# A change to a kernel

A Trainium2 kernel in Tile. Each change is traced through the code before it is run; then its result is given, and at the end why.

## The inputs

From the reference program:

~~~python
D_MODEL = 1024
BATCH = 1
SEQ = 512
DEPTH = 1
DEC_BATCH = 8
DEC_SEQ = 1
PAST_LEN = 4096
PAGE_SIZE = 128
HEAD_DIM = 64
N_HEADS_A = 16
N_KV_A = 2
GROUP_A = N_HEADS_A // N_KV_A
WINDOW_A = 128
DILATED_PAIRS = ((128, 1), (512, 4), (2048, 16))
N_GROUPS_B = 3
HEADS_PER_GROUP_B = 4
SPAN = 128
BLOCK = 128
D_FF = ((8 * D_MODEL + 2) // 3 + 255) // 256 * 256
ROPE_THETA = 10000.0
NORM_EPS = 1e-6
NEG_INF = -1e30
Q_A_WIDTH = N_HEADS_A * HEAD_DIM
KV_A_WIDTH = N_KV_A * HEAD_DIM
B_WIDTH = N_GROUPS_B * HEADS_PER_GROUP_B * HEAD_DIM
OUT_B_WIDTH = HEADS_PER_GROUP_B * HEAD_DIM
N_IN = Q_A_WIDTH + 2 * KV_A_WIDTH + 3 * B_WIDTH + 2 * D_MODEL
kernel_name = "gated_swa_sink_dilated_hybrid_step"
_drawn_inputs = setup_inputs
def setup_inputs(seed: int = 0) -> dict:
    key = jax.random.key(seed)
    ks = jax.random.split(key, 16)
    f32 = jnp.float32
    la = min(WINDOW_A, PAST_LEN)
    lb = [min(w, PAST_LEN) for (w, _) in DILATED_PAIRS]
    nrm = jax.random.normal
    return {
        "x_prompt": nrm(ks[0], (BATCH, SEQ, D_MODEL), f32),
        "x_sample": nrm(ks[1], (DEC_BATCH, DEC_SEQ, D_MODEL), f32),
        "cache_a_kv": nrm(ks[2], (DEPTH, DEC_BATCH, la, 2, N_KV_A, HEAD_DIM), f32),
        "cache_b1_kv": nrm(ks[3], (DEPTH, DEC_BATCH, lb[0], 2, HEADS_PER_GROUP_B, HEAD_DIM), f32),
        "cache_b2_kv": nrm(ks[4], (DEPTH, DEC_BATCH, lb[1], 2, HEADS_PER_GROUP_B, HEAD_DIM), f32),
        "cache_b3_kv": nrm(ks[5], (DEPTH, DEC_BATCH, lb[2], 2, HEADS_PER_GROUP_B, HEAD_DIM), f32),
        "norm1_g": 1.0 + 0.02 * nrm(ks[6], (DEPTH, D_MODEL), f32),
        "w_in": nrm(ks[7], (DEPTH, D_MODEL, N_IN), f32) * D_MODEL ** -0.5,
        "sinks": 0.5 * nrm(ks[8], (DEPTH, N_HEADS_A), f32),
        "w_pa": nrm(ks[9], (DEPTH, Q_A_WIDTH, D_MODEL), f32) * Q_A_WIDTH ** -0.5,
        "w_pb": nrm(ks[10], (DEPTH, OUT_B_WIDTH, D_MODEL), f32) * OUT_B_WIDTH ** -0.5,
        "w_o": nrm(ks[11], (DEPTH, D_MODEL, D_MODEL), f32) * D_MODEL ** -0.5,
        "norm2_g": 1.0 + 0.02 * nrm(ks[12], (DEPTH, D_MODEL), f32),
        "w_gu": nrm(ks[13], (DEPTH, D_MODEL, 2 * D_FF), f32) * D_MODEL ** -0.5,
        "w_down": nrm(ks[14], (DEPTH, D_FF, D_MODEL), f32) * D_FF ** -0.5,
        "final_norm_g": 1.0 + 0.02 * nrm(ks[15], (D_MODEL,), f32),
    }
def setup_inputs(seed=0):
    import zlib
    import numpy as np
    out = dict(_drawn_inputs(seed))
    spreads = {}
    factors = {'norm1_g': 2.737, 'sinks': 8.0, 'norm2_g': 3.936, 'final_norm_g': 2.832}
    for name, (base, spread) in spreads.items():
        noise = np.random.default_rng([zlib.crc32(name.encode()), seed]).standard_normal(out[name].shape)
        drawn = base * np.exp(spread * noise) if base else spread * noise
        out[name] = __import__('jax').numpy.asarray(drawn.astype(out[name].dtype))
    for name, factor in factors.items():
        out[name] = (out[name] * factor).astype(out[name].dtype)
    return out
~~~

## The kernel

This version passes the check below. Parts that the changes do not touch are left out, as marked.

~~~python
import math
from contextlib import ExitStack
from itertools import chain
import concourse.bass as bass
import concourse.tile as tile
from concourse import mybir
from concourse.masks import make_identity
F32 = mybir.dt.float32
F32R = mybir.dt.float32r
BF16 = mybir.dt.bfloat16
AF = mybir.ActivationFunctionType
ALU = mybir.AluOpType
AX = mybir.AxisListType
P = 128
D = 1024
NK = 8
NS = 8
NP = 512
# ... lines 19 to 24 stand in the diff
EPS = 1e-6
NEG = -1e30
SC = HD ** -0.5
C_KA, C_VA, C_QB, C_KB, C_VB, C_GA, C_GB = 1024, 1152, 1280, 2048, 2816, 3584, 4608
DIL = (1, 4, 16)
SWAP = [i ^ 1 for i in range(32)]
FB = (0.5, 0.7, 0.6, 1.0, 7.0, 3.0, 1.2)
FA2 = 0.6
FA = 0.6
COPY_FROM = 44
COPY_RATE = (0.2, 0.65)
NWO = 5
WUA = 1
NORM_AT = ((0, 0), (1, 0))
NPTA = 3
NQS = 3
NPA = 4
GAHEAD = 6
TAX = (4, 5)
LATER = 7
XCOPY = ("avav", "aaaa")
SQ = "vavaa"
AFT = (7, 7, 7, 7)
# ... lines 48 to 53 stand in the diff
    nc = tc.nc
    PSUM = bass.MemoryType.PSUM
    caches_b = (cache_b1, cache_b2, cache_b3)
    win = w_in[0]
    root = ExitStack()
    base = root.enter_context(tc.tile_pool(name="base", bufs=1, side="left"))
    wp = root.enter_context(tc.tile_pool(name="wp", bufs=2, side="left"))
    hm = root.enter_context(tc.tile_pool(name="hm", bufs=2, side="left"))
    work = root.enter_context(tc.tile_pool(name="work", bufs=2, side="left"))
    dram = root.enter_context(tc.tile_pool(name="dram", bufs=1, space=bass.MemoryType.DRAM))
    early = ExitStack()
    ep = early.enter_context(tc.tile_pool(name="ep", bufs=1, side="left"))
    apsum = ExitStack()
    mm = root.enter_context(tc.tile_pool(name="mm", bufs=2, space=PSUM))
    ps_s = apsum.enter_context(tc.tile_pool(name="ps_s", bufs=2, space=PSUM))
    ps_t = apsum.enter_context(tc.tile_pool(name="ps_t", bufs=1, space=PSUM))
    ps_o = apsum.enter_context(tc.tile_pool(name="ps_o", bufs=1, space=PSUM))
    ident = base.tile([P, P], F32, name="ident")
    make_identity(nc, ident)
# ... lines 73 to 75 left out
    nc.scalar.activation(nhalf, ones[:, 0:1], AF.Copy, scale=-0.5)
    epst = base.tile([P, 1], F32, name="epst")
    nc.vector.memset(epst, EPS)
    g2 = base.tile([P, NK], F32, name="g2")
    copies = []
    for b in range(NS):
        copies.append((o_sa[0, b, 0:127], cache_a[0, b, 1:128]))
        copies.append((o_sb1[0, b, 0:127], cache_b1[0, b, 1:128]))
        for r in range(0, 511, 256):
            e = min(r + 256, 511)
            copies.append((o_sb2[0, b, r:e], cache_b2[0, b, r + 1:e + 1]))
        for r in range(0, 2047, 512):
            e = min(r + 512, 2047)
            copies.append((o_sb3[0, b, r:e], cache_b3[0, b, r + 1:e + 1]))
    copies.reverse()
    due = [0.0]
    def issue_copy(after, n):
        due[0] += n
        with tc.issue_after(after.ins):
            while due[0] >= 1.0 and copies:
                due[0] -= 1.0
                o, i = copies.pop()
                nc.scalar.dma_start(o.rearrange("r a h d -> r (a h d)"), i.rearrange("r a h d -> r (a h d)"))
    last_load = [None]
    def load_plain(src, kc):
        def go(name):
            raw = wp.tile([P, NK, P], F32, tag="raw", name="raw_" + name, bufs=RAW)
            last_load[0] = nc.sync.dma_start(raw[:, :kc], src.rearrange("(k p) n -> p k n", p=P)).ins
            return raw
        return go
    def load_pa(m):
        def go(name):
            raw = wp.tile([P, NK, P], F32, tag="raw", name="raw_" + name, bufs=RAW)
            for kv in range(2):
                nc.sync.dma_start(raw[64 * kv:64 * kv + 64], wpa_v[kv, :, :, P * m:P * m + P])
            return raw
        return go
    pools = {}
    def split_plain(raws, kc, name, pool=wp, bufs=2):
        raw = raws[0]
        hi = pool.tile([P, NK, P], F32R, tag="whi", name="whi_" + name, bufs=bufs)
        lo = pool.tile([P, NK, P], F32R, tag="wlo", name="wlo_" + name, bufs=bufs)
        a = nc.scalar.activation(hi[:, :kc], raw[:, :kc], AF.Copy)
        nc.vector.tensor_tensor(lo[:, :kc], raw[:, :kc], hi[:, :kc].bitcast(F32), op=ALU.subtract)
# ... lines 120 to 127 stand in the diff
            lo = wp.tile([P, NK, P], F32R, tag="wlo", name="wlo_" + name, bufs=2)
            for h, c0 in enumerate(cols):
                raw = raws[h % len(raws)]
                iv = raw[:, :, c0:c0 + 64].rearrange("p k (h d) -> p k h d", h=2)
                hv = hi[:, :, 64 * h:64 * h + 64].rearrange("p k (d h) -> p k h d", h=2)
                lv = lo[:, :, 64 * h:64 * h + 64].rearrange("p k (d h) -> p k h d", h=2)
                a = nc.scalar.activation(hv, iv, AF.Copy)
                (nc.gpsimd if name in POOLW else nc.vector).tensor_tensor(lv, iv, hv.bitcast(F32), op=ALU.subtract)
            return hi, lo, a
        return go
    RAW = 3
    wpa_v = w_pa[0].rearrange("(k c d) n -> k d c n", k=2, d=HD)
    jobs = []
    def cols_of(src, c0):
        return src[:, c0:c0 + P]
    for i in range(6):
        jobs.append((f"qb{i}", NK, [load_plain(cols_of(win, C_QB + P * i), NK)], split_rope([0, 64])))
    for i in range(6):
        jobs.append((f"kb{i}", NK, [load_plain(cols_of(win, C_KB + P * i), NK)], split_rope([0, 64])))
    for i in range(6):
        jobs.append((f"vb{i}", NK, [load_plain(cols_of(win, C_VB + P * i), NK)], split_plain))
    jobs.append(("ka", NK, [load_plain(cols_of(win, C_KA), NK)], split_rope([0, 64])))
    jobs.append(("va", NK, [load_plain(cols_of(win, C_VA), NK)], split_plain))
    for i in range(4):
        jobs.append((f"qa{2 * i}", NK, [load_plain(cols_of(win, P * i), NK), load_plain(cols_of(win, 512 + P * i), NK)],
                     split_rope([0, 0])))
        jobs.append((f"qa{2 * i + 1}", NK, None, split_rope([64, 64])))
    gate = lambda i: (f"ga{i}", NK, [load_plain(cols_of(win, C_GA + P * i), NK)], split_plain)
    for i in range(4):
        jobs.append(gate(i))
    for i in range(NK):
        jobs.append((f"gb{i}", NK, [load_plain(cols_of(win, C_GB + P * i), NK)], split_plain))
    for i in range(NK):
        jobs.append((f"pb{i}", 2, [load_plain(cols_of(w_pb[0], P * i), 2)], split_plain))
    for i in range(4, GAHEAD):
        jobs.append(gate(i))
    for i in range(NK):
        jobs.append((f"pa{i}", NK, [load_pa(i)], split_plain))
        if i + GAHEAD < NK:
# ... lines 167 to 179 stand in the diff
    def load_to(n):
        while n_load[0] < min(n, len(jobs)):
            name, kc, loads, _ = jobs[n_load[0]]
            raws[n_load[0]] = [ld(f"{name}_{e}") for e, ld in enumerate(loads)] if loads else raws[n_load[0] - 1]
            n_load[0] += 1
    def split_to(n):
        while n_split[0] < min(n, len(jobs)):
            i = n_split[0]
            name, kc, _, sp = jobs[i]
            load_to(i + 2)
            hi, lo, a = sp(raws.pop(i), kc, name)
            issue_copy(a, COPY_RATE[0 if i < COPY_FROM else 1])
            ready[i] = (hi, lo)
            n_split[0] += 1
    def weights(name, ahead=1):
        n = order[name]
        split_to(n + 1)
        load_to(n + 4)
        split_to(n + 1 + ahead)
        return ready.pop(n)
    later = []
    def run_later():
        while later:
            later.pop(0)()
    def project_steps(ps, w, kc, xh, xl, k0=0, first=True, last=True, hs=(0, 1), spans=None):
        hi, lo = w
        sls = [slice(*e) for e in (spans or [SPAN[h] for h in hs])]
        for k in range(kc):
            st, en = first and k == 0, last and k == kc - 1
            for i, sl in enumerate(sls):
                nc.tensor.matmul(ps[i], hi[:, k], xh[:, k0 + k, sl], start=st, stop=False)
                nc.tensor.matmul(ps[i], hi[:, k], xl[:, k0 + k, sl], start=False, stop=False)
            for i, sl in enumerate(sls):
                last_mm[0] = nc.tensor.matmul(ps[i], lo[:, k], xh[:, k0 + k, sl], start=False, stop=en).ins
            if k == min(LATER, kc - 1):
                run_later()
            yield 0.333 * len(hs)
    def project(*a, **k):
        for _ in project_steps(*a, **k):
            pass
# ... lines 220 to 235 left out
    def mm_tile(name):
        t = mm.tile([P, 1024], F32, tag="mm", name=name)
        return t, (t[:, 256:512], t[:, 512:776]), t[:, 256:776]
    h_hi = hm.tile([P, NK, T], F32R, tag="hm", name="h_hi")
    h_lo = hm.tile([P, NK, T], F32R, tag="hm", name="h_lo")
# ... lines 241 to 249 left out
    n1 = n1ctx.enter_context(tc.tile_pool(name="n1", bufs=1, side="right"))
# ... lines 251 to 254 left out
    g1 = n1.tile([P, NK], F32, name="g1")
# ... lines 256 to 271 left out
    def norm_square(j):
        c0, n, _ = blocks[j]
        if SQ[j] == "v":
            sq = n1.tile([P, D], F32, tag="sqv", name=f"sq{j}")
            nc.vector.tensor_tensor_reduce(out=sq[:n], in0=xts[j][:n], in1=xts[j][:n], scale=1.0, scalar=0.0,
                                           op0=ALU.mult, op1=ALU.add, accum_out=st[:n, j:j + 1])
        else:
            sq = n1.tile([P, D], F32, tag="sqa", name=f"sq{j}")
            nc.scalar.activation(sq[:n], xts[j][:n], AF.Square, accum_out=st[:n, j:j + 1])
    def norm_roots():
        nc.vector.tensor_scalar(st[:, 5:10], st[:, 0:5], 1.0 / D, EPS, op0=ALU.mult, op1=ALU.add)
        nc.gpsimd.tensor_tensor(st[:, 10:15], st[:, 5:10], nhalf.to_broadcast([P, 5]), op=ALU.pow)
        for j in range(5):
            n = blocks[j][1]
            dg = n1.tile([P, P], F32, tag="dgx", name=f"dgx{j}", bufs=5)
# ... lines 287 to 293 left out
    def half_x(h):
        sl = slice(256 * h, 256 * h + 256)
# ... lines 296 to 301 left out
        for i in range(4):
# ... lines 303 to 308 left out
            dst = x_t[:, 2 * i:2 * i + 2, sl]
# ... lines 310 to 313 left out
    def sample_x():
# ... lines 315 to 318 left out
        hs = n1.tile([P, NK, NS], F32, name="hs")
# ... lines 320 to 322 left out
    def norm_spread():
        for js in ((0, 1, 2, 3), (4,)):
            c0, c1 = blocks[js[0]][0], blocks[js[-1]][0] + blocks[js[-1]][1]
            bc = bank_of(f"spr{js[0]}")
            for i, j in enumerate(js):
                c, n, _ = blocks[j]
# ... lines 329 to 332 left out
    st = n1.tile([P, 15], F32, name="st")
    nc.vector.memset(st, 1.0)
    gt = mm.tile([P, 1024], F32, tag="mm", name="g1t")
# ... lines 336 to 359 left out
    def rope(ps2, dst, name, blocked=False):
        roped.add(name)
        z = work.tile([P, T], F32, tag="z", name="z_" + name)
        zs = work.tile([P, T], F32, tag="zs", name="zs_" + name)
# ... lines 364 to 366 left out
        nc.vector.tensor_tensor(zs, zs, sin, op=ALU.mult)
# ... lines 368 to 380 left out
            zr = work.tile([P, T], F32, tag="zs", name="zr_" + name)
# ... lines 382 to 391 left out
        tp = ps_t.tile([P, 512], F32, tag="t", name="tt_" + name)
# ... lines 393 to 398 left out
    bw = bmix.enter_context(tc.tile_pool(name="bw", bufs=2, side="right"))
    bs = bmix.enter_context(tc.tile_pool(name="bs", bufs=1, side="right"))
# ... lines 401 to 422 left out
        sl = slice(pr * P, pr * P + P)
# ... lines 424 to 448 left out
        kc = bs.tile([P, 4, 256], F32, tag="kvc", name=f"kc{g}{b0}", bufs=3)
# ... lines 450 to 455 left out
        nc.gpsimd.tensor_tensor(kc, kc, qc, op=ALU.mult)
# ... lines 457 to 483 left out
        tp = ps_t.tile([P, 512], F32, tag="t", name="tps")
# ... lines 485 to 540 left out
        _, pst, ps2 = mm_tile(f"psqb{ch}")
# ... lines 542 to 562 left out
        _, pst, ps2 = mm_tile(f"pskb{ch}")
# ... lines 564 to 572 left out
        _, pst, ps2 = mm_tile(f"psvb{ch}")
# ... lines 574 to 587 left out
        def go():
            tv = to_tokens(z, QORD, "va")
            nc.scalar.activation(va, tv, AF.Copy)
            tv = to_tokens(ka, [384], "ka")
            nc.vector.tensor_copy(nat(ka_l), unperm(tv[:, 0]))
            ts_ = ps_s.tile([P, 512], F32, tag="s", name="vsa")
            nc.tensor.transpose(ts_[:NS, :P], z[:, NP:], ident)
            nc.tensor.transpose(ts_[:NS, P:2 * P], ka[:, NP:], ident)
            nc.vector.tensor_copy(kva_s[:, 1], ts_[:NS, :P])
            nc.vector.tensor_copy(nat(kva_s[:, 0]), unperm(ts_[:NS, P:2 * P]))
            nc.gpsimd.dma_start(o_pa[0, 0, :, 0].rearrange("t h d -> t (h d)"), ka_l)
            nc.gpsimd.dma_start(o_pa[0, 0, :, 1].rearrange("t h d -> t (h d)"), va[:, 3])
            nc.gpsimd.dma_start(o_sa[0, :, 127].rearrange("b a h d -> b a (h d)"), kva_s)
# ... lines 601 to 605 left out
        _, pst, ps2 = mm_tile(f"psga{m}")
# ... lines 607 to 612 left out
        nc.scalar.activation(ta, ta, AF.Tanh, scale=0.5)
# ... lines 614 to 616 left out
        _, pst, ps2 = mm_tile("pska")
# ... lines 618 to 620 left out
        _, pst, ps2 = mm_tile("psva")
# ... lines 622 to 702 left out
    units = [(pr, c) for pr in range(2) for c in range(4)]
# ... lines 704 to 728 left out
    aw = amix.enter_context(tc.tile_pool(name="aw", bufs=2, side="right"))
# ... lines 730 to 756 left out
    def a_scores(qd, j, kv):
        m0 = 128 if j == 0 else 0
        rows = slice(64 * kv, 64 * kv + 64)
        h0 = kv * 8 + qd * 4
# ... lines 761 to 767 left out
        st = aw.tile([P, 6, 4], F32, tag="sta", name=f"sta{qd}{j}{kv}", bufs=3)
        for i2 in range(2):
# ... lines 770 to 775 left out
            for e in range(2):
                i = 2 * i2 + e
                nc.vector.tensor_tensor_reduce(out=p[:, i, m0:], in0=s[:, 256 * e + m0:256 * e + 256], in1=mask_a[:, m0:],
                                               scale=1.0, scalar=NEG, op0=ALU.add, op1=ALU.max, accum_out=st[:, 0, i:i + 1])
# ... lines 780 to 789 left out
    def a_values(qd, j, ps):
        rel = (1,) if j == 0 else (0, 1)
        pts_ = {}
        for r in rel:
            for kv in range(2):
                tp = ps_t.tile([P, 512], F32, tag="t", name=f"ta{qd}{j}{kv}{r}")
# ... lines 796 to 822 left out
    def a_sample():
# ... lines 824 to 833 left out
        for b4 in range(2):
            tp = ps_t.tile([P, 512], F32, tag="t", name=f"tka{b4}")
# ... lines 836 to 866 left out
        tp = ps_t.tile([P, 512], F32, tag="t", name="tpsa")
# ... lines 868 to 880 left out
        for kv in range(2):
            rows = slice(64 * kv, 64 * kv + 64)
            nc.scalar.activation(oa_hi[rows, :, NP:], pov[rows, :, :, kv], AF.Copy)
            nc.vector.tensor_tensor(oa_lo[rows, :, NP:], pov[rows, :, :, kv], oa_hi[rows, :, NP:].bitcast(F32), op=ALU.subtract)
    samp = a_sample()
    prev = None
    for unit in [(qd, j) for qd in range(2) for j in range(4)] + [None]:
        sg_ = both_scores(*unit) if unit else None
        vg_ = a_values(*prev) if prev else None
        ps = None
        while sg_ is not None or vg_ is not None:
            if sg_ is not None:
                done, ps = advance(sg_)
                sg_ = None if done else sg_
            fill(FA)
            if vg_ is not None:
                done, _ = advance(vg_)
                vg_ = None if done else vg_
            fill(FA2)
        prev = (*unit, ps) if unit else None
        next(samp, None)
    for _ in samp:
        pass
    fill(1e9)
    run_later()
    amix.close()
    apsum.close()
    xr = root.enter_context(tc.tile_pool(name="xr", bufs=1, side="right"))
    x2 = xr.tile([P, NK, T], F32, name="x2")
    lps = root.enter_context(tc.tile_pool(name="lps", bufs=4, space=PSUM))
    lw = root.enter_context(tc.tile_pool(name="lw", bufs=2, side="right"))
    nc.sync.dma_start(x2, x_spill)
    mid = ExitStack()
    mp = mid.enter_context(tc.tile_pool(name="mp", bufs=1, side="right"))
    m_hi = mp.tile([P, NK, T], F32R, name="m_hi")
    m_lo = mp.tile([P, NK, T], F32R, name="m_lo")
    for m in range(NK):
        w = weights(f"pa{m}")
        _, pst, ps2 = mm_tile(f"pspa{m}")
        project(pst, w, NK, oa_hi, oa_lo)
        ta = tas.pop(m)
        nc.vector.scalar_tensor_tensor(ta, ta, 1.0, ps2, op0=ALU.add, op1=ALU.mult)
        nc.vector.tensor_tensor(ta, ta, tb[:, m], op=ALU.add)
        nc.scalar.activation(m_hi[:, m], ta, AF.Copy, scale=0.5)
        nc.vector.scalar_tensor_tensor(m_lo[:, m], ta, 0.5, m_hi[:, m].bitcast(F32), op0=ALU.mult, op1=ALU.subtract)
        if m + GAHEAD < NK:
            for _ in gate_a(m + GAHEAD):
# ... lines 928 to 949 stand in the diff
            summed[h] = (a.ins, v.ins)
# ... lines 951 to 1053 stand in the diff
        dst = y_p[0, t0:t0 + P * w].rearrange("(b p) d -> p b d", p=P)
# ... lines 1055 to 1061 stand in the diff
    def emit(js):
        n, w = tok[js[0]][1], len(js)
        st = fin.tile([P, 2, 2], F32, name=f"fst{js[0]}")
        nc.vector.tensor_reduce(out=st[:n, 0, :w], in_=ssq[:n, js[0]:js[0] + w], op=ALU.add, axis=AX.X)
        nc.vector.tensor_scalar(st[:n, 0, :w], st[:n, 0, :w], 1.0 / D, EPS, op0=ALU.mult, op1=ALU.add)
        nc.gpsimd.tensor_tensor(st[:n, 1, :w], st[:n, 0, :w], nhalf[:n].to_broadcast([n, w]), op=ALU.pow)
        dst, src = put(js, st[:, 1], D)
        nc.scalar.dma_start(dst[:, :, 512:], src[:, :, 512:])
    LAST = ((3, 0, P), (4, P, P), (0, 2 * P, NS))
    fpart = fin.tile([P, 9], F32, name="fpart")
# ... lines 1072 to 1128 stand in the diff
        nc.scalar.dma_start(o.rearrange("r a h d -> r (a h d)"), i.rearrange("r a h d -> r (a h d)"))
    root.close()
_INS = ["x_prompt", "x_sample", "cache_a_kv", "cache_b1_kv", "cache_b2_kv", "cache_b3_kv", "norm1_g", "w_in", "sinks",
        "w_pa", "w_pb", "w_o", "norm2_g", "w_gu", "w_down", "final_norm_g"]
_OUTS = [(1, 512, 1024), (8, 1, 1024), (1, 1, 128, 2, 2, 64), (1, 1, 128, 2, 4, 64), (1, 1, 512, 2, 4, 64), (1, 1, 512, 2, 4, 64),
         (1, 8, 128, 2, 2, 64), (1, 8, 128, 2, 4, 64), (1, 8, 512, 2, 4, 64), (1, 8, 2048, 2, 4, 64)]
def _constants():
    import numpy as np
    f = np.float32
    half = HD // 2
    inv = f(1.0) / np.power(10000.0, np.arange(half) / half).astype(f)
    pos = np.concatenate([np.arange(NP, dtype=f), np.full(NS, 4096.0, f)])
    r = np.arange(P) % HD
    ang = (pos[None, :] * inv[r // 2][:, None]).astype(f)
    sgn = np.where(r % 2 == 0, -1.0, 1.0).astype(f)
    cos, sin = np.cos(ang).astype(f), (np.sin(ang) * sgn[:, None]).astype(f)
    q = np.arange(P)[:, None]
    k = np.arange(P)[None, :]
    mask_a = np.concatenate([np.where(k >= q, 0.0, NEG), np.where(k <= q, 0.0, NEG)], 1).astype(f)
    mask_b = np.full((P, 4, 512), NEG, f)
    r2 = np.arange(256)[None, :]
    for c in range(4):
        t = 4 * q + c
        i = q // 32
        key = 128 * np.maximum(i - 1, 0) + r2
        ok = (key <= t) & (key >= t - 128)
        mask_b[:, c, :256] = np.where(ok, 0.0, NEG)
        mask_b[:, c, 256:384] = np.where(k <= q, 0.0, NEG)
        mask_b[:, c, 384:] = np.where((k <= q) & ((q - k) % 4 == 0), 0.0, NEG)
    mask_r = (np.arange(P)[:, None] // 16 == np.arange(NS)[None, :]).astype(f)
    return {"k_cos": cos, "k_sin": sin, "k_mask_a": mask_a, "k_mask_b": mask_b, "k_mask_r": mask_r}
def kernel(**inputs):
    import numpy as np
# ... lines 1162 to 1165 left out
    feeds = {f"in_{n}": np.ascontiguousarray(inputs[n]) for n in _INS}
    feeds.update(_constants())
    for name, a in feeds.items():
        arrays[name] = a
        args.append(nc.dram_tensor(name, a.shape, mybir.dt.from_np(a.dtype), kind="ExternalInput").ap())
    for i, shape in enumerate(_OUTS):
        args.append(nc.dram_tensor(f"out_{i}", shape, F32, kind="ExternalOutput").ap())
# ... lines 1173 to 1176 left out
~~~

## The check

Each version is built for the chip and then run in the instruction-level simulator with its race detector on. The run must end, and the outputs must be finite and agree with the reference within bounds. A version can fail by a data race, a semaphore race, a deadlock, NaN or inf, wrong values, a read of memory that it has not written, or a refusal by the build. The simulator fills memory that was never written with NaN and refuses most reads of bytes that still belong to an earlier tile. Tile gives a tile its slot at its first write; tiles of one tag take their slots in the order in which the code first writes them, while other ready work may be reordered; a deadlock over slots is found when the kernel is built.

## Change 1, to the kernel above

~~~diff
--- before.py
+++ after.py
@@ -19,6 +19,8 @@
 T = NS + NP
 HT = 264
 SPAN = ((0, 256), (256, T))
+HH = T // 2
+SPAN2 = ((0, HH), (HH, T))
 HD = 64
 DFF = 2816
 NF = DFF // P
@@ -48,6 +50,9 @@
 LOADS = 'w142w3cw'
 ORDERED = 1
 POOLW = ("qb0", "qb1")
+NCL = 2
+NLA = 4
+STEP_RATE = 0.2
 def trunk_kernel(tc, x_prompt, x_sample, cache_a, cache_b1, cache_b2, cache_b3, norm1_g, w_in, sinks,
                  w_pa, w_pb, w_o, norm2_g, w_gu, w_down, final_g, cos_d, sin_d, mask_a_d, mask_b_d, mask_r_d,
                  y_p, y_s, o_pa, o_pb1, o_pb2, o_pb3, o_sa, o_sb1, o_sb2, o_sb3):
@@ -120,8 +125,12 @@
         return hi, lo, a
     def split_wo(raws, kc, name):
         return split_plain(raws, kc, name, pools["wo"], NWO)
-    def split_ff(raws, kc, name):
-        return split_plain(raws, kc, name, pools["ff"], 2)
+    def split_cl(raws, kc, name):
+        raw, wt = raws[0], pools["cl"]
+        e = 2 * int(name[2:])
+        a = nc.scalar.activation(wt[:, e], raw, AF.Copy)
+        nc.vector.tensor_tensor(wt[:, e + 1], raw, wt[:, e].bitcast(F32), op=ALU.subtract)
+        return wt[:, e], wt[:, e + 1], a
     def split_rope(cols):
         def go(raws, kc, name):
             hi = wp.tile([P, NK, P], F32R, tag="whi", name="whi_" + name, bufs=2)
@@ -167,13 +176,9 @@
             jobs.append(gate(i + GAHEAD))
     for i in range(NK):
         jobs.append((f"wo{i}", NK, [load_plain(cols_of(w_o[0], P * i), NK)], split_plain if i < NK - NWO else split_wo))
-    for i in range(NF):
+    for i in range(NCL):
         jobs.append((f"wg{i}", NK, [load_plain(cols_of(w_gu[0], P * i), NK)], split_plain))
-        jobs.append((f"wu{i}", NK, [load_plain(cols_of(w_gu[0], DFF + P * i), NK)], split_ff))
-    for i in range(NK):
-        for k0 in (0, 8, 16):
-            kc = min(8, NF - k0)
-            jobs.append((f"wd{i}_{k0}", kc, [load_plain(w_down[0, k0 * P:(k0 + kc) * P, P * i:P * i + P], kc)], split_ff if (i * 3 + k0 // 8) % 2 else split_plain))
+        jobs.append((f"wu{i}", NK, [load_plain(cols_of(w_gu[0], DFF + P * i), NK)], split_cl))
     order = {j[0]: n for n, j in enumerate(jobs)}
     n_load, n_split = [0], [0]
     raws, ready = {}, {}
@@ -928,22 +933,26 @@
                 pass
     late.close()
     early.close()
-    def bank(name, h):
-        t = lps.tile([P, 512], F32, tag="b", name=name)
-        return t[:, :SPAN[h][1] - SPAN[h][0]]
+    def bank(name):
+        return lps.tile([P, 512], F32, tag="b", name=name)[:, :HH]
+    def banks(name):
+        t = mm.tile([P, 1024], F32, tag="mm", name=name)
+        return t[:, :HH], t[:, 512:512 + HH]
     turns = [0]
-    def pair(name, kind=None):
+    def pair(name):
         turns[0] += 1
-        if (kind or "mb"[turns[0] % 2]) == "m":
-            return mm_tile(name)[1]
-        return [bank(f"{name}{h}", h) for h in range(2)]
+        if turns[0] % 2 == 0:
+            return banks(name)
+        return [bank(f"{name}{h}") for h in range(2)]
     pools["wo"] = mid.enter_context(tc.tile_pool(name="wop", bufs=NWO, side="right"))
-    accs = [lw.tile([P, SPAN[h][1] - SPAN[h][0]], F32, tag=f"acc{h}", name=f"acc{h}", bufs=1) for h in range(2)]
+    nw = mid.enter_context(tc.tile_pool(name="nw", bufs=2, side="right"))
+    op2 = root.enter_context(tc.tile_pool(name="op2", bufs=2, side="left"))
+    accs = [nw.tile([P, HH], F32, tag=f"acc{h}", name=f"acc{h}", bufs=1) for h in range(2)]
     summed = {}
     def residual(m, h, pso):
-        sl = slice(*SPAN[h])
+        sl = slice(*SPAN2[h])
         nc.vector.tensor_tensor(x2[:, m, sl], x2[:, m, sl], pso, op=ALU.add)
-        sq = accs[h] if m == 0 else work.tile([P, HT], F32, tag="z", name=f"sqo{h}{m}")[:, :SPAN[h][1] - SPAN[h][0]]
+        sq = accs[h] if m == 0 else work.tile([P, HT], F32, tag="z", name=f"sqo{h}{m}")[:, :HH]
         a = nc.scalar.activation(sq, x2[:, m, sl], AF.Square)
         if m:
             v = nc.vector.tensor_tensor(accs[h], accs[h], sq, op=ALU.add)
@@ -951,103 +960,270 @@
     for m in range(NK - NWO):
         w = weights(f"wo{m}")
         psos = pair(f"pso{m}")
-        project(psos, w, NK, m_hi, m_lo)
+        project(psos, w, NK, m_hi, m_lo, spans=SPAN2)
         for h in range(2):
             residual(m, h, psos[h])
     wos = {}
-    h2_hi = hm.tile([P, NK, T], F32R, tag="hm", name="h2_hi")
-    h2_lo = hm.tile([P, NK, T], F32R, tag="hm", name="h2_lo")
+    QOF = {(0, 0): 0, (1, 0): 1, (1, 1): 2, (0, 1): 3}
+    hq = op2.tile([P, 4, 4, HH], F32, tag="opT", name="hq")
+    hb_hi = hm.tile([P, 4, 4, HH], F32R, tag="hm", name="hb_hi")
+    hb_lo = hm.tile([P, 4, 4, HH], F32R, tag="hm", name="hb_lo")
+    pools["cl"] = op2.tile([P, 2 * NCL, NK, P], F32R, tag="opT", name="wcl")
     def norm2(h):
         acc = accs[h]
-        blk = ((0, P), (P, P), (2 * P, NS))[:2 + h]
-        wd = SPAN[h][1] - SPAN[h][0]
-        pn = bank(f"psn{h}", h)
+        blk = ((0, P), (P, P), (2 * P, HH - 2 * P))
+        pn = bank(f"psn{h}")
         for i, (c, n) in enumerate(blk):
             nc.tensor.matmul(pn[:n, i:i + 1], acc[:, c:c + n], ones[:, 0:1], start=(i == 0), stop=True, skip_group_check=True)
-        rt = lw.tile([P, 6], F32, tag="rt", name=f"rt{h}")
+        rt = nw.tile([P, 6], F32, tag="rt", name=f"rt{h}")
         nc.vector.memset(rt, 1.0)
         for i, (c, n) in enumerate(blk):
             nc.vector.tensor_scalar(rt[:n, i:i + 1], pn[:n, i:i + 1], 1.0 / D, EPS, op0=ALU.mult, op1=ALU.add)
         nc.gpsimd.tensor_tensor(rt[:, 3:6], rt[:, 0:3], nhalf.to_broadcast([P, 3]), op=ALU.pow)
         yield
-        bc = bank(f"psr{h}", h)
+        bc = bank(f"psr{h}")
         for i, (c, n) in enumerate(blk):
-            dg = lw.tile([P, P], F32, tag="dg", name=f"dg{h}{i}", bufs=3)
+            dg = nw.tile([P, P], F32, tag="dg", name=f"dg{h}{i}", bufs=3)
             nc.vector.tensor_scalar_mul(dg[:n, :n], ident[:n, :n], rt[:n, 3 + i:4 + i])
             nc.tensor.matmul(bc[:, c:c + n], ones[:n, :], dg[:n, :n], start=(i == 0), stop=True, skip_group_check=True)
-        sl = slice(*SPAN[h])
+        sl = slice(*SPAN2[h])
         for m in range(NK):
-            hf = work.tile([P, HT], F32, tag="zs", name=f"h2f{h}{m}")[:, :wd]
-            nc.vector.scalar_tensor_tensor(hf, x2[:, m, sl], g2[:, m:m + 1], bc, op0=ALU.mult, op1=ALU.mult)
-            nc.scalar.activation(h2_hi[:, m, sl], hf, AF.Copy)
-            (nc.gpsimd if h == 0 and m % 2 else nc.vector).tensor_tensor(h2_lo[:, m, sl], hf, h2_hi[:, m, sl].bitcast(F32), op=ALU.subtract)
+            q, i = QOF[m % 2, h], m // 2
+            nc.vector.scalar_tensor_tensor(hq[:, q, i], x2[:, m, sl], g2[:, m:m + 1], bc, op0=ALU.mult, op1=ALU.mult)
+            nc.scalar.activation(hb_hi[:, q, i], hq[:, q, i], AF.Copy)
+            (nc.gpsimd if h == 0 and m % 2 else nc.vector).tensor_tensor(hb_lo[:, q, i], hq[:, q, i], hb_hi[:, q, i].bitcast(F32), op=ALU.subtract)
     norms = [norm2(h) for h in range(2)]
     for h in range(2):
         for m in range(NK - NWO, NK):
             if h == 0:
                 wos[m] = weights(f"wo{m}")
-            pso = mm_tile(f"pso{m}")[1][h] if m % 2 else bank(f"pso{m}{h}", h)
-            project((pso,), wos[m], NK, m_hi, m_lo, hs=(h,))
+            pso = banks(f"pso{m}")[h] if m % 2 else bank(f"pso{m}{h}")
+            project((pso,), wos[m], NK, m_hi, m_lo, hs=(h,), spans=SPAN2[h:h + 1])
             residual(m, h, pso)
             if h == 1 and m == NK - NWO:
                 next(norms[0])
             if h == 1 and m == NK - NWO + 1:
                 next(norms[0], None)
-    mid.close()
-    gp = root.enter_context(tc.tile_pool(name="gp", bufs=1, side="left"))
-    g_hi = gp.tile([P, NF, T], F32R, name="g_hi")
-    g_lo = gp.tile([P, NF, T], F32R, name="g_lo")
-    ffp = root.enter_context(tc.tile_pool(name="ffp", bufs=2, side="left"))
-    pools["ff"] = ffp
-    def gated(m, h, pg, pu):
-        sl = slice(*SPAN[h])
-        sg = work.tile([P, HT], F32, tag="z", name=f"sg{m}{h}")[:, :SPAN[h][1] - SPAN[h][0]]
-        nc.scalar.activation(sg, pg, AF.Silu)
-        nc.vector.tensor_tensor(sg, sg, pu, op=ALU.mult)
-        nc.scalar.activation(g_hi[:, m, sl], sg, AF.Copy)
-        nc.vector.tensor_tensor(g_lo[:, m, sl], sg, g_hi[:, m, sl].bitcast(F32), op=ALU.subtract)
+    gq = {}
+    def new_gq(i):
+        gq[i] = op2.tile([P, 4, HH], F32, tag="gq", name=f"gq{i}")
+    def project_q(ps, w, h):
+        hi, lo = w
+        for k in range(NK):
+            q, i = QOF[k % 2, h], k // 2
+            nc.tensor.matmul(ps, hi[:, k], hb_hi[:, q, i], start=k == 0, stop=False)
+            nc.tensor.matmul(ps, hi[:, k], hb_lo[:, q, i], start=False, stop=False)
+            nc.tensor.matmul(ps, lo[:, k], hb_hi[:, q, i], start=False, stop=k == NK - 1)
+    new_gq(0)
     wgu = []
-    for m in range(2):
+    for m in range(NCL):
         with tc.issue_after(summed[1][0]) if m + 1 > WUA else ExitStack(), tc.issue_after(summed[1][1]) if m + 1 > WUA else ExitStack():
             wgu.append((weights(f"wg{m}"), weights(f"wu{m}")))
-    for h in range(2):
-        for m in range(2):
-            pg, pu = mm_tile(f"psg{m}{h}")[1][h], bank(f"psu{m}{h}", h)
-            project((pg,), wgu[m][0], NK, h2_hi, h2_lo, hs=(h,))
-            if h == 0 and (m, 0) in NORM_AT:
-                next(norms[1], None)
-            project((pu,), wgu[m][1], NK, h2_hi, h2_lo, hs=(h,))
-            if h == 0 and (m, 1) in NORM_AT:
-                next(norms[1], None)
-            gated(m, h, pg, pu)
-    for m in range(2, NF):
-        pgs, pus = pair(f"psg{m}", "m"), pair(f"psu{m}", "b")
-        project(pgs, weights(f"wg{m}"), NK, h2_hi, h2_lo)
-        project(pus, weights(f"wu{m}"), NK, h2_hi, h2_lo)
-        for h in range(2):
-            gated(m, h, pgs[h], pus[h])
-    fin = root.enter_context(tc.tile_pool(name="fin", bufs=1, side="left"))
-    ytp = hm.tile([P, 4, D], F32, tag="hm", name="ytp")
-    yts = hm.tile([P, 2, D], F32, tag="hm", name="yts")
-    gf = yts[:, 1]
-    nc.gpsimd.dma_start(gf, final_g.unsqueeze(0).to_broadcast([P, D]))
+    def classical(m, h):
+        pg, pu = banks(f"psg{m}{h}")[h], bank(f"psu{m}{h}")
+        project_q(pg, wgu[m][0], h)
+        if h == 0 and (m, 0) in NORM_AT:
+            next(norms[1], None)
+        project_q(pu, wgu[m][1], h)
+        if h == 0 and (m, 1) in NORM_AT:
+            next(norms[1], None)
+        g = gq[m // 2][:, QOF[m % 2, h]]
+        nc.scalar.activation(g, pg, AF.Silu)
+        nc.vector.tensor_tensor(g, g, pu, op=ALU.mult)
+    for m in range(NCL):
+        classical(m, 0)
+    for _ in norms[1]:
+        pass
+    mid.close()
+    op3 = root.enter_context(tc.tile_pool(name="op3", bufs=2, side="right"))
+    ffp = root.enter_context(tc.tile_pool(name="ffp", bufs=1, side="right"))
+    fin = root.enter_context(tc.tile_pool(name="fin", bufs=1, side="right"))
+    TQ = {"q4": 0, "q5": 1, "q6": 2, "q7": 3}
+    BQ = {"q1": 0, "q2": 1, "q3": 2}
+    trickle = []
+    def sums(b, th, tl, i, engines):
+        t = ffp.tile([P, 4, HH], F32, tag="t", name=f"t{nsum[0]}")
+        nsum[0] += 1
+        def op(e, o, x, y, f):
+            return lambda: engines[e].tensor_tensor(t[:, o], x, y, op=f)
+        return [op(0, 1, b[:, 0], b[:, 3], ALU.subtract), op(1, 3, b[:, 3], b[:, 2], ALU.subtract),
+                op(2, 2, b[:, 2], t[:, 1], ALU.add), op(3, 0, b[:, 1], t[:, 2], ALU.subtract),
+                lambda: nc.scalar.activation(th[:, :, i], t, AF.Copy),
+                lambda: nc.vector.tensor_tensor(tl[:, :, i], t, th[:, :, i].bitcast(F32), op=ALU.subtract)]
+    nsum = [0]
+    ht_hi = op3.tile([P, 4, 4, HH], F32R, tag="opT", name="ht_hi")
+    ht_lo = op3.tile([P, 4, 4, HH], F32R, tag="opT", name="ht_lo")
+    for i in range(4):
+        for f in sums(hq[:, :, i], ht_hi, ht_lo, i, (nc.vector, nc.gpsimd, nc.vector, nc.gpsimd)):
+            f()
+    GROUPS = ((0, 4), (4, 4), (8, 3))
+    ops_of = {"h": (hb_hi, hb_lo, ht_hi, ht_lo)}
+    def group_ops(j):
+        if j not in ops_of:
+            ops_of[j] = (op3.tile([P, 3, 4, HH], F32R, tag="opB", name=f"gb_hi{j}"), op3.tile([P, 3, 4, HH], F32R, tag="opB", name=f"gb_lo{j}"),
+                         (op3 if j == 2 else op2).tile([P, 4, 4, HH], F32R, tag="opT", name=f"gt_hi{j}"),
+                         (op3 if j == 2 else op2).tile([P, 4, 4, HH], F32R, tag="opT", name=f"gt_lo{j}"))
+        return ops_of[j]
+    def split_pair(n):
+        j = min(n // 4, 2)
+        i = n - GROUPS[j][0]
+        b = gq.pop(n)
+        def parts():
+            bh, bl, th, tl = group_ops(j)
+            nc.scalar.activation(bh[:, :, i], b[:, :3], AF.Copy)
+            nc.vector.tensor_tensor(bl[:, :, i], b[:, :3], bh[:, :, i].bitcast(F32), op=ALU.subtract)
+            trickle[:0] = sums(b, th, tl, i, (nc.vector, nc.gpsimd, nc.vector, nc.gpsimd))
+        trickle.append(parts)
+    class Unit:
+        def __init__(self, kind, n, p=0):
+            self.kind, self.n, self.p = kind, n, p
+            self.name = f"u{n}" if kind == "h" else f"d{n}{p}"
+            self.np = 4 if kind == "h" else GROUPS[n][1]
+            self.w = {}
+        def load(self):
+            self.raw = []
+            for e in range(2):
+                if self.kind == "h":
+                    src = cols_of(w_gu[0], e * DFF + P * self.n)
+                else:
+                    k0 = 2 * GROUPS[self.n][0] * P
+                    src = w_down[0, k0:k0 + 2 * self.np * P, P * (2 * self.p + e):P * (2 * self.p + e) + P]
+                pool = ffp if n_raw[0] % 4 == 3 else wp
+                raw = pool.tile([P, NK, P], F32, tag="raw", name=f"raw_{self.name}{e}", bufs=1 if pool is ffp else RAW)
+                n_raw[0] += 1
+                nc.sync.dma_start(raw[:, :2 * self.np], src.rearrange("(k p) n -> p k n", p=P))
+                self.raw.append(raw[:, :2 * self.np].rearrange("p (i e) n -> p e i n", e=2))
+        def prepare(self, q):
+            (a11, a12), (a21, a22) = ((r[:, 0], r[:, 1]) for r in self.raw)
+            if q == "q5":
+                self.s = [ffp.tile([P, 4, P], F32, tag="s", name=f"s{self.name}{e}", bufs=2)[:, :self.np] for e in range(2)]
+                nc.gpsimd.tensor_tensor(self.s[0], a21, a22, op=ALU.add)
+                nc.gpsimd.tensor_tensor(self.s[1], self.s[0], a11, op=ALU.add)
+                nc.gpsimd.tensor_tensor(a21, a11, a21, op=ALU.add)
+            if q == "q3":
+                nc.gpsimd.tensor_tensor(self.s[1], self.s[1], a12, op=ALU.add)
+            src = {"q1": a11, "q2": a12, "q4": a22, "q7": a21}.get(q)
+            if src is None:
+                src = self.s[0 if q == "q5" else 1]
+            e = n_op[0] % 2
+            if e == 0:
+                pool = ffp if n_op[0] // 2 % 3 == 2 else wp
+                n = 1 if pool is ffp else 2
+                op_pair[:] = [pool.tile([P, NK, P], F32R, tag=t, name=f"{t}_{self.name}{q}", bufs=n) for t in ("whi", "wlo")]
+            n_op[0] += 1
+            hi, lo = (t[:, 4 * e:4 * e + self.np] for t in op_pair)
+            a = nc.scalar.activation(hi, src, AF.Copy)
+            nc.vector.tensor_tensor(lo, src, hi.bitcast(F32), op=ALU.subtract)
+            issue_copy(a, STEP_RATE)
+            self.w[q] = (hi, lo)
+        def product(self, q, ps, start):
+            hi, lo = self.w.pop(q)
+            bh, bl, th, tl = ops_of[self.kind if self.kind == "h" else self.n]
+            xh, xl, j = (th, tl, TQ[q]) if q in TQ else (bh, bl, BQ[q])
+            for i in range(self.np):
+                first, end = start and i == 0, i == self.np - 1
+                nc.tensor.matmul(ps, hi[:, i], xh[:, j, i], start=first, stop=False, skip_group_check=True)
+                nc.tensor.matmul(ps, hi[:, i], xl[:, j, i], start=False, stop=False, skip_group_check=True)
+                nc.tensor.matmul(ps, lo[:, i], xh[:, j, i], start=False, stop=end, skip_group_check=True)
+        def run(self, q):
+            tt, sub, add = nc.vector.tensor_tensor, ALU.subtract, ALU.add
+            if q == "q1":
+                self.a, self.e = banks(f"psa_{self.name}")
+                self.zs = work.tile([P, T], F32, tag="zs", name=f"zs{self.name}")
+                self.z = work.tile([P, T], F32, tag="z", name=f"z{self.name}")
+                self.s1, self.u = self.zs[:, :HH], self.zs[:, HH:]
+                self.v, self.c22 = self.z[:, :HH], self.z[:, HH:]
+            if q == "q4":
+                self.f = bank(f"psf_{self.name}")
+            if q == "q6":
+                self.b = bank(f"psb_{self.name}")
+            self.product(q, {"q1": self.a, "q2": self.a, "q3": self.e, "q5": self.e}.get(q, None) if q in ("q1", "q2", "q3", "q5")
+                         else self.f if q == "q4" else self.b, q in ("q1", "q4", "q5", "q6"))
+            if q == "q1":
+                nc.scalar.activation(self.s1, self.a, AF.Copy)
+            if q == "q6":
+                tt(self.v, self.b, self.s1, op=sub)
+            (self.gated if self.kind == "h" else self.down)(q, tt, sub, add)
+        def gated(self, q, tt, sub, add):
+            if q == "q1" and self.n % 2 == 0:
+                new_gq(self.n // 2)
+            g = gq[self.n // 2]
+            g0, g1 = (g[:, QOF[self.n % 2, h]] for h in range(2))
+            if q == "q7":
+                tt(self.u, self.b, self.s1, op=sub)
+                tt(self.c22, self.u, self.e, op=sub)
+                tt(self.u, self.u, self.f, op=add)
+            if q == "q2":
+                nc.scalar.activation(g0, self.a, AF.Silu)
+                nc.gpsimd.tensor_tensor(g0, g0, self.u, op=ALU.mult)
+            if q == "q3":
+                tt(self.v, self.e, self.v, op=sub)
+                nc.scalar.activation(g1, self.v, AF.Silu)
+                nc.gpsimd.tensor_tensor(g1, g1, self.c22, op=ALU.mult)
+                if self.n % 2:
+                    split_pair(self.n // 2)
+        def down(self, q, tt, sub, add):
+            xa, xb = x2[:, 2 * self.p], x2[:, 2 * self.p + 1]
+            h0, h1 = slice(0, HH), slice(HH, T)
+            if q == "q6":
+                nc.gpsimd.tensor_tensor(xa[:, h1], xa[:, h1], self.v, op=sub)
+            if q == "q4":
+                tt(xb[:, h0], xb[:, h0], self.f, op=add)
+            if q == "q7":
+                tt(self.u, self.b, self.s1, op=sub)
+                tt(xb[:, h1], xb[:, h1], self.e, op=sub)
+                xv = xb.rearrange("p (h t) -> p h t", h=2)
+                nc.gpsimd.tensor_tensor(xv, xv, self.u.unsqueeze(1).to_broadcast([P, 2, HH]), op=add)
+            if q == "q2":
+                tt(xa[:, h0], xa[:, h0], self.a, op=add)
+            if q == "q3":
+                tt(xa[:, h1], xa[:, h1], self.e, op=add)
+    n_raw, n_op, op_pair = [0], [0], []
+    units = [Unit("h", n) for n in range(NCL, 9)] + [Unit("d", 0, p) for p in range(4)]
+    units += [Unit("h", n) for n in range(9, 17)] + [Unit("d", 1, p) for p in range(4)]
+    units += [Unit("h", n) for n in range(17, NF)] + [Unit("d", 2, p) for p in range(4)]
+    steps_ = []
+    for n, u in enumerate(units):
+        steps_ += [(u, "q1")] + ([(units[n - 1], "q3")] if n else []) + [(u, q) for q in ("q5", "q6", "q4", "q7", "q2")]
+    steps_.append((units[-1], "q3"))
+    loaded_u, prepared = [0], [0]
+    def load_units(n):
+        while loaded_u[0] < min(n, len(units)):
+            units[loaded_u[0]].load()
+            loaded_u[0] += 1
+    def prepare_to(n):
+        while prepared[0] < min(n, len(steps_)):
+            u, q = steps_[prepared[0]]
+            load_units(units.index(u) + (1 if q in ("q1", "q3", "q5") else 2))
+            u.prepare(q)
+            prepared[0] += 1
+    load_units(1)
+    for m in range(NCL):
+        classical(m, 1)
+        prepare_to(NLA * m)
+    split_pair(0)
+    fin_t = {}
+    def yt_of(j):
+        return fin_t["s"][:NS, 0] if j == 0 else fin_t["p"][:, j - 1]
+    tok = [(NP, NS)] + [(P * j, P) for j in range(4)]
     ssq = fin.tile([P, 5, NK], F32, name="ssq")
-    def yt_of(j):
-        return yts[:NS, 0] if j == 0 else ytp[:, j - 1]
-    tok = [(NP, NS)] + [(P * j, P) for j in range(4)]
+    ML = NK - 2
+    def start_final():
+        fin_t["p"] = op2.tile([P, 4, D], F32, tag="opT", name="ytp")
+        fin_t["s"] = op2.tile([P, 2, D], F32, tag="opT", name="yts")
+        nc.gpsimd.dma_start(fin_t["s"][:, 1], final_g.unsqueeze(0).to_broadcast([P, D]))
     def finish(m, js):
-        def go():
-            mc = slice(P * m, P * m + P)
-            tp = lps.tile([P, 512], F32, tag="b", name=f"ty{m}{js[-1]}")
-            for i, j in enumerate(js):
-                c0, n = tok[j]
-                nc.tensor.transpose(tp[:n, P * i:P * i + P], x2[:, m, c0:c0 + n], ident)
-            for i, j in enumerate(js):
-                c0, n = tok[j]
-                sq = lw.tile([P, P], F32, tag="sqy", name=f"sqy{m}{j}")
-                nc.scalar.activation(sq[:n], tp[:n, P * i:P * i + P], AF.Square, accum_out=ssq[:n, j, m:m + 1])
-                nc.vector.tensor_tensor(yt_of(j)[:, mc], tp[:n, P * i:P * i + P], gf[:n, mc], op=ALU.mult)
-        return go
+        gf = fin_t["s"][:, 1]
+        mc = slice(P * m, P * m + P)
+        tp = lps.tile([P, 512], F32, tag="b", name=f"ty{m}{js[-1]}")
+        for i, j in enumerate(js):
+            c0, n = tok[j]
+            nc.tensor.transpose(tp[:n, P * i:P * i + P], x2[:, m, c0:c0 + n], ident)
+        for i, j in enumerate(js):
+            c0, n = tok[j]
+            sq = lw.tile([P, P], F32, tag="sqy", name=f"sqy{m}{j}")
+            nc.scalar.activation(sq[:n], tp[:n, P * i:P * i + P], AF.Square, accum_out=ssq[:n, j, m:m + 1])
+            nc.vector.tensor_tensor(yt_of(j)[:, mc], tp[:n, P * i:P * i + P], gf[:n, mc], op=ALU.mult)
     def put(js, st, c1):
         w = len(js)
         t0 = tok[js[0]][0]
@@ -1055,7 +1231,7 @@
         for i, j in enumerate(js):
             nc.vector.tensor_scalar_mul(yt_of(j)[:, :512], yt_of(j)[:, :512], st[:, i:i + 1])
             nc.scalar.activation(yt_of(j)[:, 512:c1], yt_of(j)[:, 512:c1], AF.Copy, scale=st[:, i:i + 1])
-        src = ytp[:, js[0] - 1:js[0] - 1 + w]
+        src = fin_t["p"][:, js[0] - 1:js[0] - 1 + w]
         for i in range(w):
             nc.sync.dma_start(dst[:, i, :512], src[:, i, :512])
         return dst, src
@@ -1072,57 +1248,57 @@
     def emit_part():
         nc.vector.memset(fpart, 1.0)
         for i, (j, c, n) in enumerate(LAST):
-            nc.vector.tensor_reduce(out=fpart[:n, i:i + 1], in_=ssq[:n, j, :NK - 1], op=ALU.add, axis=AX.X)
+            t = fin.tile([P, 1], F32, name=f"fp{i}")
+            nc.vector.tensor_reduce(out=t[:n], in_=ssq[:n, j, :ML], op=ALU.add, axis=AX.X)
+            nc.vector.tensor_tensor(fpart[:n, i:i + 1], t[:n], ssq[:n, j, ML + 1:], op=ALU.add)
             nc.vector.tensor_scalar(fpart[:n, i:i + 1], fpart[:n, i:i + 1], 1.0 / D, EPS, op0=ALU.mult, op1=ALU.add)
     def emit_last():
-        m, h = NK - 1, 1
+        m, t0 = ML, 2 * P
         mc = slice(P * m, P * m + P)
-        sq = fin.tile([P, HT], F32, name="sqlast")
-        nc.scalar.activation(sq, x2[:, m, SPAN[h][0]:], AF.Square)
+        gf = fin_t["s"][:, 1]
+        sq = fin.tile([P, T - 2 * P], F32, name="sqlast")
+        nc.scalar.activation(sq, x2[:, m, t0:], AF.Square)
         tp = lps.tile([P, 512], F32, tag="b", name="tylast")
         pn = lps.tile([P, 512], F32, tag="b", name="psnf")
         for i, (j, c, n) in enumerate(LAST):
-            nc.tensor.transpose(tp[:n, P * i:P * i + P], x2[:, m, SPAN[h][0] + c:SPAN[h][0] + c + n], ident)
+            nc.tensor.transpose(tp[:n, P * i:P * i + P], x2[:, m, t0 + c:t0 + c + n], ident)
         for i, (j, c, n) in enumerate(LAST):
             nc.tensor.matmul(pn[:n, i:i + 1], sq[:, c:c + n], ones[:, 0:1], start=(i == 0), stop=True, skip_group_check=True)
         for c, e, n in ((0, 2, P), (2, 3, NS)):
             nc.vector.scalar_tensor_tensor(fpart[:n, 3 + c:3 + e], pn[:n, c:e], 1.0 / D, fpart[:n, c:e], op0=ALU.mult, op1=ALU.add)
         st = fpart[:, 6:9]
         nc.gpsimd.tensor_tensor(st, fpart[:, 3:6], nhalf.to_broadcast([P, 3]), op=ALU.pow)
-        dst, src = put((3, 4), st, P * m)
         for i, (j, c, n) in enumerate(LAST):
             nc.vector.scalar_tensor_tensor(yt_of(j)[:, mc], tp[:n, P * i:P * i + P], st[:n, i:i + 1], gf[:n, mc], op0=ALU.mult, op1=ALU.mult)
+        m1 = P * ML + P
+        for i, j in enumerate((3, 4)):
+            nc.scalar.activation(yt_of(j)[:, m1:], yt_of(j)[:, m1:], AF.Copy, scale=st[:, i:i + 1])
+        dst, src = put((3, 4), st, P * m)
         nc.scalar.dma_start(dst[:, :, 512:], src[:, :, 512:])
         yj = yt_of(0)
-        nc.vector.tensor_scalar_mul(yj[:, :P * m], yj[:, :P * m], st[:NS, 2:3])
+        for c0, c1 in ((0, P * m), (m1, D)):
+            nc.vector.tensor_scalar_mul(yj[:, c0:c1], yj[:, c0:c1], st[:NS, 2:3])
         nc.sync.dma_start(y_s.rearrange("s o d -> (s o) d"), yj)
-    def down(m, h, pd):
-        sl = slice(*SPAN[h])
-        nc.vector.tensor_tensor(x2[:, m, sl], x2[:, m, sl], pd, op=ALU.add)
-    PIECES = ((0, 8), (8, 8), (16, NF - 16))
-    for m in range(NK):
-        pds = pair(f"psd{m}", "m")
-        if m < NK - 1:
-            for k0, kc in PIECES:
-                project(pds, weights(f"wd{m}_{k0}"), kc, g_hi, g_lo, k0=k0, first=k0 == 0, last=k0 + kc == NF)
-        else:
-            wds = {}
-            for h in range(2):
-                for k0, kc in PIECES:
-                    if h == 0:
-                        wds[k0] = weights(f"wd{m}_{k0}")
-                    project(pds[h:h + 1], wds[k0], kc, g_hi, g_lo, k0=k0, first=k0 == 0, last=k0 + kc == NF, hs=(h,))
-                if h == 0:
-                    down(m, 0, pds[0])
-                    later.append(finish(m, (1, 2)))
-                    later.append(lambda: emit((1, 2)))
-                    later.append(emit_part)
-        for h in range(2):
-            if m < NK - 1 or h == 1:
-                down(m, h, pds[h])
-        if m < NK - 1:
-            later.append(finish(m, (1, 2, 3, 4)))
-            later.append(finish(m, (0,)))
+    ending = []
+    for n, (u, q) in enumerate(steps_):
+        prepare_to(n + 1 + NLA)
+        u.run(q)
+        if u.kind == "d" and u.n == 2:
+            if q == "q1" and u.p == 0:
+                start_final()
+            if q == "q7":
+                ending += [lambda m=2 * u.p + 1: finish(m, (1, 2, 3, 4)), lambda m=2 * u.p + 1: finish(m, (0,))]
+            if q == "q2" and u.p == 3:
+                ending += [lambda: finish(ML, (1, 2)), emit_part, lambda: emit((1, 2))]
+            if q == "q3" and u.p < 3:
+                ending += [lambda m=2 * u.p: finish(m, (1, 2, 3, 4)), lambda m=2 * u.p: finish(m, (0,))]
+        for _ in range(2):
+            if trickle:
+                trickle.pop(0)()
+        if ending and q not in ("q7",) and not (u.kind == "d" and u.n == 2 and u.p == 3 and q == "q2"):
+            ending.pop(0)()
+    for f in ending:
+        f()
     emit_last()
     while copies:
         o, i = copies.pop()
~~~

### Trace

1. The hunks in diff order.
 - Constants: `HH = 260`, `SPAN2`, `NCL`, `NLA`, `STEP_RATE`.
 - `split_cl` writes slices of `pools["cl"]`. The job list ends after two gate/up pairs.
 - `bank`/`banks` give 260 columns of a `lps` bank or of the two `mm` banks. `nw` (right, in `mid`) and `op2` (left) are new.
 - `norm2` writes `hq`, `hb_hi`, `hb_lo` as [P,4,4,260] quadrants.
 - `classical` does blocks 0 and 1. `op3`, `ffp`, `fin` open on the right after `mid.close()`.
 - `sums`, `group_ops`, `split_pair`, `trickle` build the operands of a seven-product 2x2 scheme. `Unit` loads, prepares and runs it.
 - `steps_` is the schedule. `finish`, `emit_part`, `emit_last` are moved to the `ending` list, with `ML = 6`.

2. Algebra. `QOF` gives b0=b11, b1=b21, b2=b22, b3=b12. `sums` gives t1=b11-b12, t3=b12-b22, t2=b22+t1, t0=b21-t2. `prepare` gives s0=a21+a22, s1=s0+a11, a21:=a11+a21, and later s1+=a12. This is Winograd's form with the second weight row negated. Then C11=p1+p2, C12=p1-p6+p5+p3, C21=p6+p7-p1+p4, C22=p6+p7-p1-p5. In `gated`, `u` = (p6+p7)-p1, `c22` = u-p5, u+=p4, `v` = e-(p6-p1). All four agree. `down` adds the same terms to `xa`, `xb`. The signs close.

3. PSUM. `a` and `e` lie in the two banks of one `mm` tile, `f` and `b` in `lps`. Starts are set for q1, q4, q5, q6. So q2 adds onto `a`, q3 onto `e`, q7 onto `b`. The Trainium skill's PSUM page says a `first_mm` clears only its own bank's bits, and no other group shares these banks. The hardware allows the intermediate reads of `a`, `e`, `b` between matmuls of a group when synchronised, Tile orders them, and the product matmuls all have `skip_group_check=True`. Banks: 2x2 + 4 = 8. Closed.

4. Weight slots. Do pieces outrun `whi`/`wlo`? Pair k of operands goes to `ffp` when k%3==2, else to `wp`: three pairs, six operands. At n=0 operands 0-4 are prepared. At n=2 operand 6 needs pair 0, whose users, steps 0 and 1, are already written. Closed by `prepare_to(n + 1 + NLA)`. Four raw slots hold two units, and unit u+1 is loaded from q6 of u, after q3 of u-1 is prepared. The `s` tiles of u are first written at q5, after q3 of u-1 was prepared. Closed.

5. Space after `mid.close()`, bytes per partition: wp 28672, hm 33280, work 8320, op2 33280+8320, xr 16640, lw 1024, op3 33280+24960, ffp 4160+4096+4096+8192, fin about 1300. The sum is about 209620 against about 208 KiB. `base` is partly left out; the printed part is `ident` at 512 bytes and small columns. No overflow is shown.

6. Slots of `opT` in `op3`: `ht_hi`, `ht_lo`, then `gt_hi2`, `gt_lo2`. The first write of `gt_hi2` is for pair 8, written after u17's q3, while `ht_hi` is read until u21's q7. Is that a cycle? The blocked copy holds `t` (one slot), so the sums of pairs 9 and 10 wait, and `gq[9]` is kept. `gq[10]` takes the slot of `gq[8]`, whose readers write `t` before the blocked copy. u18 to u21 need nothing of group 2, so they finish and free `ht_hi`. No cycle.

7. Does each down group have its operands written before its products read them? `steps_ += [(u, "q1")] + ([(units[n - 1], "q3")] if n else [])` puts q1 of a unit before q3 of the unit before it. A pair is handed to `split_pair` only in q3 of its odd block.
 - Group 0 (blocks 0-7): the hidden units before it are `range(NCL, 9)`, so u8 stands between. u7's q3 falls after u8's q1. `parts` plus six ops is seven, at two per step, done within the rest of u8. Closed.
 - Group 1 (blocks 8-15): `range(9, 17)` ends with u16, again one unit of delay. Closed.
 - Group 2 (blocks 16-21): `range(17, NF)` with NF = 22 ends with u21 itself. No unit stands between u21 and `Unit("d", 2, 0)`.

8. The last group by hand. The steps read: u21 q2, d20 q1, u21 q3, d20 q5. At d20 q1, `ops_of[2]` exists, made for pair 8. `product` runs `for i in range(self.np)` with np=3 and reads `bh[:, 0, i]`, `bl[:, 0, i]` for i = 0, 1, 2. Index 2 is pair 10. Its only writers are in `parts`, `nc.scalar.activation(bh[:, :, i], ...)` and the following subtract, put on `trickle` by `split_pair(10)` inside `gated` at u21's q3, the next step. So the matmul is written before its operand's writer. Tile takes the dependency in code order: it makes the later copy wait for this read instead of the reverse.

9. Could something else have filled those bytes? `gb_hi2` takes a slot of `opB` (two slots) that held a tile of group 1. Writes for pairs 8 and 9 cover i=0 and i=1 only. Index 2 has no write under `gb_hi2`, so its bytes are still the earlier tile's. Reordering cannot help.

10. The next step repeats the fault. At u21 q3 two trickle ops run, `parts` and one sum. d20 q5 then runs its product on `th[:, 1, 2]` before the copy into `th`, five ops further on, has been written. Step 8 is met first.

11. The ending, briefly. `finish(6, (1, 2))` follows q2 of d23, `emit_part` follows the two `finish(7, ...)` entries in the list, and `emit_last` follows q3. `ssq[:n, j, :ML]` and column 7 are written by then. Closed.

12. Weighing. Algebra, banks, weight slots and the `opT` hand-over hold. The product q1 of the first unit of group 2 reads operand index 2 before any write to it, on every schedule. Wrong values would be the result if the read were let through, but the simulator refuses bytes that belong to an earlier tile. The forecast is a read of unwritten memory or another tile's data.

Verdict before the run: it reads memory that it has not written, or goes out of bounds (chance of passing: 4 in 100).

### Result

The version read memory that it had not written, or went out of bounds.

~~~text
RuntimeError: Attempt to read data for sbuf tensor gb_hi2_9367 (id: 892) accessed memory that's potentially conflicting with
  - gb_lo1_7751 (line 1063, 
~~~

## Trying a fix

Step 8 found this fault: the refused tile `gb_hi2` is `bh` of group 2, and the conflicting `gb_lo1` is the earlier `opB` owner that step 9 expects. The message is cut after line 1063. Step 10 shows that reordering alone is insufficient; `trickle` must also be emptied.

~~~diff
--- before.py
+++ after.py
@@ -1185,5 +1185,8 @@
     steps_ = []
     for n, u in enumerate(units):
-        steps_ += [(u, "q1")] + ([(units[n - 1], "q3")] if n else []) + [(u, q) for q in ("q5", "q6", "q4", "q7", "q2")]
+        lead, prior = [(u, "q1")], ([(units[n - 1], "q3")] if n else [])
+        if u.kind == "d" and u.n == 2 and u.p == 0:
+            lead, prior = prior, lead
+        steps_ += lead + prior + [(u, q) for q in ("q5", "q6", "q4", "q7", "q2")]
     steps_.append((units[-1], "q3"))
     loaded_u, prepared = [0], [0]
@@ -1283,4 +1286,7 @@
     for n, (u, q) in enumerate(steps_):
         prepare_to(n + 1 + NLA)
+        if u.kind == "d" and u.p == 0 and q == "q1":
+            while trickle:
+                trickle.pop(0)()
         u.run(q)
         if u.kind == "d" and u.n == 2:
~~~

u21's q3 now precedes d20's q1, and with the loop all of pair 10's blocked and sum operands are written before that product. Groups 0 and 1 reach their drain with `trickle` empty. Weight preparation follows the same swapped list, so its slot distances stay the same. `gt_hi2` still waits only for u21's q7, which needs nothing from group 2. No space is added. The remaining risk is a later fault in the ending or a numerical bound not reached in the first run. Chance of passing: 80 in 100.

The patched version passed the check.

The run confirms that the refused read is gone and that the outputs agree; the patched version was not run on a chip. It does not test either hunk alone. The patch cures the fault by writing group 2's last operands before d20's products read them. It gives up u21's q3 standing behind d20's q1 there. Step 10 counts in the old order. With u21's q3 first, the two pops after it run `parts` and one sum, and the two pops after d20's q1 run two more sums, so without the drain the copy into `th` would still be written after q5's product. Since `parts` is already written before q1 in this order, emptying `trickle` just before d20's q5 would also mend it.

## Why change 1 failed

The deciding rule is Tile's own: a dependency follows the order in which the code writes the instructions, so a read written before its producer does not wait for it. One more hidden unit protected groups 0 and 1, and the last group has none. Before the change, plain projections read `g_hi` and `g_lo` only after every `gated` call had been written.

A chip would be harmed (not run): Tile makes the late copy wait for the early read, so the matmul multiplies stale data into the output.

The trace in hindsight. The trace's forecast was right for the right cause, and steps 7 to 9 decided it. Step 10's "five ops further on" holds counted from `parts`; counted after the two ops that run at u21's q3, three sums come first and the copy is the fourth. The second fault named there is real in order, and the patched version removes it with the `while trickle` drain.

Step 1 is wrong that `emit_last` goes on the `ending` list: it is called directly after that list is emptied. Step 7 is wrong that a pair is handed over only in q3 of its odd block: pair 0, made by `classical`, is handed over by the plain `split_pair(0)` before the step loop. Neither slip touches group 2.

The doubts on space, weight slots and the `opT` hand-over in steps 4 to 6 are settled by the patched version, which keeps those lines and passes. Step 5 rested on a `base` pool that is partly left out.

To carry over. When work is queued in steps and consumed by an interleaved schedule, check the last group separately. Find the step that queues its final operand, count the queue's pops, and compare with the first step that reads that operand.
